# A change to a kernel

A Trainium2 kernel in Tile. Each change is traced through the code before it is run; then its result is given, and at the end why.

## The inputs

From the reference program:

~~~python
D_MODEL = 1024
BATCH = 1
SEQ = 1024
DEPTH = 1
DEC_BATCH = 8
DEC_SEQ = 8
PAST_LEN = 8192
PAGE_SIZE = 128
PLE_DIM = 256
NORM_EPS = 1e-6
GLA_HEADS = 4
GLA_DK = 64
GLA_DV = 128
GLA_KEY = GLA_HEADS * GLA_DK
GLA_VAL = GLA_HEADS * GLA_DV
GLA_GATE_RANK = 16
GLA_GATE_TEMP = 16.0
GLA_CHUNK = 16
GDN_HEADS = 4
GDN_DK = 128
GDN_DV = 128
GDN_KEY = GDN_HEADS * GDN_DK
GDN_VAL = GDN_HEADS * GDN_DV
GDN_CHUNK = 64
CONV_WIDTH = 4
CONV_CH = 2 * GDN_KEY + GDN_VAL
IN_SPLITS = (GLA_KEY, GLA_KEY, GLA_VAL, GLA_GATE_RANK, GLA_VAL,
             CONV_CH, GDN_HEADS, GDN_HEADS, GDN_VAL,
             D_MODEL, D_MODEL)
IN_COLS = sum(IN_SPLITS)
kernel_name = "hybrid_gla_gated_deltanet_decode_step"
_drawn_inputs = setup_inputs
def setup_inputs(seed: int = 0) -> dict:
    key = jax.random.key(seed)
    ks = jax.random.split(key, 24)
    f32 = jnp.float32
    nrm = lambda k, shape, scale: jax.random.normal(k, shape, f32) * scale
    dt = jnp.exp(jax.random.uniform(ks[12], (DEPTH, GDN_HEADS), f32,
                                    minval=float(np.log(1e-3)), maxval=float(np.log(1e-1))))
    return {
        "x_prompt": nrm(ks[0], (BATCH, SEQ, D_MODEL), 1.0),
        "x_sample": nrm(ks[1], (DEC_BATCH, DEC_SEQ, D_MODEL), 1.0),
        "state_gla": nrm(ks[2], (DEPTH, DEC_BATCH, GLA_HEADS, GLA_DK, GLA_DV), 0.5),
        "state_gdn": nrm(ks[3], (DEPTH, DEC_BATCH, GDN_HEADS, GDN_DK, GDN_DV), 0.5),
        "state_conv": nrm(ks[4], (DEPTH, DEC_BATCH, CONV_WIDTH - 1, CONV_CH), 1.0),
        "p_prompt": nrm(ks[5], (DEPTH, BATCH, SEQ, PLE_DIM), 1.0),
        "p_sample": nrm(ks[6], (DEPTH, DEC_BATCH, DEC_SEQ, PLE_DIM), 1.0),
        "norm_w": 1.0 + nrm(ks[7], (DEPTH, D_MODEL), 0.02),
        "w_in": nrm(ks[8], (DEPTH, D_MODEL, IN_COLS), D_MODEL ** -0.5),
        "w_gla_gate": nrm(ks[9], (DEPTH, GLA_GATE_RANK, GLA_KEY), GLA_GATE_RANK ** -0.5),
        "b_gla_gate": nrm(ks[10], (DEPTH, GLA_KEY), 0.1),
        "gla_norm_w": 1.0 + nrm(ks[11], (DEPTH, GLA_DV), 0.02),
        "conv_w": nrm(ks[13], (DEPTH, CONV_WIDTH, CONV_CH), CONV_WIDTH ** -0.5),
        "gdn_a_log": jnp.log(jax.random.uniform(ks[14], (DEPTH, GDN_HEADS), f32, minval=1.0, maxval=16.0)),
        "gdn_dt_bias": dt + jnp.log(-jnp.expm1(-dt)),
        "gdn_norm_w": 1.0 + nrm(ks[15], (DEPTH, GDN_DV), 0.02),
        "w_up_gla": nrm(ks[16], (DEPTH, GLA_VAL, D_MODEL), GLA_VAL ** -0.5),
        "w_up_gdn": nrm(ks[17], (DEPTH, GDN_VAL, D_MODEL), GDN_VAL ** -0.5),
        "w_out": nrm(ks[18], (DEPTH, D_MODEL, D_MODEL), D_MODEL ** -0.5),
        "w_ple_gate": nrm(ks[19], (DEPTH, D_MODEL, D_MODEL), D_MODEL ** -0.5),
        "w_ple": nrm(ks[20], (DEPTH, PLE_DIM, D_MODEL), PLE_DIM ** -0.5),
        "final_norm_w": 1.0 + nrm(ks[21], (D_MODEL,), 0.02),
    }
def setup_inputs(seed=0):
    import zlib
    import numpy as np
    out = dict(_drawn_inputs(seed))
    spreads = {}
    factors = {}
    for name, (base, spread) in spreads.items():
        noise = np.random.default_rng([zlib.crc32(name.encode()), seed]).standard_normal(out[name].shape)
        drawn = base * np.exp(spread * noise) if base else spread * noise
        out[name] = __import__('jax').numpy.asarray(drawn.astype(out[name].dtype))
    for name, factor in factors.items():
        out[name] = (out[name] * factor).astype(out[name].dtype)
    return out
~~~

## The kernel

This version passes the check below. Parts that the changes do not touch are left out, as marked.

~~~python
from contextlib import ExitStack
import numpy as np
import concourse.bass as bass
import concourse.tile as tile
from concourse import mybir
from concourse._compat import with_exitstack
F32 = mybir.dt.float32
F32R = mybir.dt.float32r
U8 = mybir.dt.uint8
AF = mybir.ActivationFunctionType
ALU = mybir.AluOpType
PSUM = bass.MemoryType.PSUM
DRAM = bass.MemoryType.DRAM
P = 128
NP = 1024
NS = 64
T = NP + NS
CH = [(0, 384), (384, 384), (768, 320)]
EPS = 1e-6
NBLK = 34
Y1, Y2 = 1, 1
NWARM = 4
UW, HW = 1116, 544
ORDER = "g0 g1 q0 k0 g2 q1 k1 v0 g3 a0 a1 q2 k2 v1 a2 a3 q3 k3 v2 g4 g5 v3 b0 b1 b2 b3"
C_ID, C_TRI, C_TRB, C_SEG, C_NEG, C_NGS, C_MKS, C_SCN, C_SEL = 0, 128, 256, 384, 512, 640, 704, 768, 832
C_N = 840
V_NW, V_BG, V_GLA, V_GDN, V_FW, V_CW = 0, 8, 10, 11, 12, 20
V_N = 68
B_Q, B_K, B_GDN, B_ZA, B_ZB, B_GA, B_GB = 0, 2, 4, 16, 20, 24, 32
# ... lines 30 to 46 left out
class _Side:
    def __init__(self, units, banks):
        self.free_units, self.free_banks = units, banks
        self.tasks, self.blocked = [], False
    def spawn(self, gen):
        self.tasks.append([gen, 0])
    def tick(self):
        moved = False
        self.blocked = False
        for t in list(self.tasks):
            if t[1] > 0:
                t[1] -= 1
# ... lines 59 to 65 left out
            except StopIteration:
                self.tasks.remove(t)
                moved = True
        return moved
    def until(self, cond):
        while not cond():
            assert self.tick(), "the side tasks wait for each other"
    def units(self, n):
        while self.free_units < n or self.blocked:
            self.blocked = True
            yield -1
        self.free_units -= n
    def banks(self, n):
        while self.free_banks < n:
            yield -1
        self.free_banks -= n
@with_exitstack
def tile_hybrid_step(ctx: ExitStack, tc: tile.TileContext, xT, pT, wmain, wv0, wv1, wup, wout, wpg, wpl, wgate,
# ... lines 84 to 86 left out
    NU, NB = 18, 5
    cp = ctx.enter_context(tc.tile_pool(name="cp", bufs=1))
    xp = ctx.enter_context(tc.tile_pool(name="xp", bufs=1))
    wp = ctx.enter_context(tc.tile_pool(name="wp", bufs=2))
    up = ctx.enter_context(tc.tile_pool(name="up", bufs=NU))
    mp = ctx.enter_context(tc.tile_pool(name="mp", bufs=8 - NB, space=PSUM))
    rp = ctx.enter_context(tc.tile_pool(name="rp", bufs=NB, space=PSUM))
    dp = ctx.enter_context(tc.tile_pool(name="dp", bufs=1, space=DRAM))
    rec = ExitStack()
    kp = rec.enter_context(tc.tile_pool(name="kp", bufs=1))
    sd = _Side(NU, NB)
    def unit(name, dt=F32):
        return up.tile([P, UW], dt, tag="u", name=name)
    def half(name):
        return kp.tile([P, HW], F32, tag="half", name=name, bufs=4)
    def small(name):
        return kp.tile([P, P], F32, tag="sm", name=name, bufs=8)
    def col(name, w=NS):
        return kp.tile([P, NS], F32, tag="col", name=name, bufs=12)[:, 0:w]
    def tiny(name, w=9):
        return kp.tile([P, 18], F32, tag="tiny", name=name, bufs=32)[:, 0:w]
    def wide(name):
        return up.tile([P, 384], F32, tag="wide", name=name, bufs=4)
    def xtile(name, c, dt=F32R):
        return xp.tile([P, 8, CH[c][1]], dt, tag=("xa", "xa", "xb")[c], name=name, bufs=(4, 4, 2)[c])
    def rps(name):
        return rp.tile([P, 512], F32, tag="rp", name=name)
    def mps(name):
        return mp.tile([P, 512], F32, tag="mp", name=name)
    def ufree(n=1):
        sd.free_units += n
    def bfree(n=1):
        sd.free_banks += n
    mm = nc.tensor.matmul
    V, A, G, PE = nc.vector, nc.scalar, nc.gpsimd, nc.tensor
    load = nc.sync.dma_start
    wlist, wready, wraw = [], [], []
    def w_load(raw=False):
        if wlist:
            src, n, w, hw = wlist.pop(0)
            wr = unit("wrv") if raw else wp.tile([P, 1088], F32, tag="wr", name="wr")
            wr = wr[:, :n * w].rearrange("p (k n) -> p k n", n=w)
            load(wr, src)
            wraw.append((wr, n, w, hw))
    def w_split(eng=None, more=True):
        if wraw:
            wr, n, w, hw = wraw.pop(0)
            wh, wl = hw(n, w)
            A.copy(wh, wr)
            (eng or G).tensor_tensor(wl, wr, wh.bitcast(F32), op=ALU.subtract)
            wready.append((wh, wl))
            if more:
                w_load()
    def w_next():
        if not wready:
            w_split()
        r = wready.pop(0)
        return r
    def hw_main(n, w):
        return tuple(wp.tile([P, 1024], F32R, tag=t, name=t)[:, :n * w].rearrange("p (k n) -> p k n", n=w)
                     for t in ("wh", "wl"))
    def hw_unit(n, w):
        return tuple(unit(t, F32R)[:, :n * w].rearrange("p (k n) -> p k n", n=w) for t in ("wvh", "wvl"))
    def after(ins, before):
        tc.add_manual_dep(ins, before.name, mybir.DependencyInfo(mybir.DependencyClass.NoSync, mybir.DependencyReason.DATA),
                          reason="order on the engine")
    ones = cp.tile([P, P], F32, tag="ones", name="ones")
    V.memset(ones, 1.0)
    eps_t = cp.tile([P, 4], F32, tag="eps", name="eps_t")
    V.memset(eps_t[:, 0:1], EPS)
    V.memset(eps_t[:, 1:2], 1.0)
    eps_c, one_c = eps_t[:, 0:1], eps_t[:, 1:2]
    pc = cp.tile([P, V_N], F32, tag="pc", name="pc")
    acts = nc.scalar.preload_act_table_set("natural_log_exp_and_others").ins
    xr = []
    def x_load(c):
        o, w = CH[c]
        gs = []
        for k0, n in (((0, 6), (6, 2)), ((0, 2), (2, 2), (4, 2), (6, 2)), ((0, 3), (3, 3), (6, 2)))[c]:
            if c == 0:
                t = xtile(f"xr{c}{k0}", 2, F32).rearrange("p k w -> p (k w)")
            else:
                t = unit(f"xr{c}{k0}")
            tv = t[:, :n * w].rearrange("p (k w) -> p k w", k=n)
            for i in range(0, n, 2):
                m = min(2, n - i)
                load(tv[:, i:i + m], xT[k0 + i:k0 + i + m, :, o:o + w].rearrange("k p w -> p k w"))
            gs += [tv[:, k] for k in range(n)]
        xr.append(gs)
    xh, xl, xs = [], [], []
    def x_stat(c):
        o, w = CH[c]
        ps = rps(f"ssx{c}")
        ac = None
        for k in range(8):
            sq = wide(f"sqx{c}{k}")
            if c < 2 and k % 2:
                G.tensor_tensor(sq[:, :w], xr[c][k], xr[c][k], op=ALU.mult)
            else:
                A.activation(sq[:, :w], xr[c][k], AF.Square)
            if ac is None:
                ac = sq
            else:
                V.tensor_tensor(ac[:, :w], ac[:, :w], sq[:, :w], op=ALU.add)
        mm(ps[:, :w], ones, ac[:, :w], start=True, stop=True)
        rs = wide(f"rsx{c}")[:, :w]
        A.activation(rs, ps[:, :w], AF.Ln, bias=eps_c, scale=1.0 / 1024)
        A.activation(rs, rs, AF.Exp, scale=-0.5)
        xs.append(rs)
        return ac
    def x_raw(c):
        h_, l_ = xtile(f"xh{c}", c), xtile(f"xl{c}", c)
        xh.append(h_)
        xl.append(l_)
        for k in range(8):
            nw = pc[:, V_NW + k:V_NW + k + 1]
            A.mul(h_[:, k], xr[c][k], nw)
            V.scalar_tensor_tensor(l_[:, k], xr[c][k], nw, h_[:, k].bitcast(F32), op0=ALU.mult, op1=ALU.subtract)
    def x_norm(c):
        if c == len(xh):
            xh.append(xtile(f"xh{c}", c))
            xl.append(xtile(f"xl{c}", c))
        h_, l_ = xh[c], xl[c]
        for k in range(8):
            xn = xr[c][k]
            V.scalar_tensor_tensor(xn, xn, pc[:, V_NW + k:V_NW + k + 1], xs[c], op0=ALU.mult, op1=ALU.mult)
            A.copy(h_[:, k], xn)
            (G if k % 2 else V).tensor_tensor(l_[:, k], xn, h_[:, k].bitcast(F32), op=ALU.subtract)
    def prod(ps, w, ws, base, hi, lo, n, size=6, lo_last=False):
        wh, wl = ws
        seq, late = [], []
        for k in range(n):
            seq += [(wh[:, base + k], hi(k)), (wh[:, base + k], lo(k))]
            (late if lo_last else seq).append((wl[:, base + k], hi(k)))
        seq += late
        for i, (l_, r_) in enumerate(seq):
            mm(ps[:, :w], l_, r_, start=i == 0, stop=i == len(seq) - 1)
            if i % size == size - 1 and i < len(seq) - 1:
                sd.tick()
    def xprod(ps, c, ws, hh, ll, lo_last=False):
        prod(ps, CH[c][1], ws, 0, lambda k: hh[c][:, k], lambda k: ll[c][:, k], 8, lo_last=lo_last)
    def in_block(evac, name, chunks=(0, 1, 2), ws=None, lo_last=False):
        if ws is None:
            ws = w_next()
            w_split()
        for c in chunks:
            o, w = CH[c]
            ps = mps(f"in{name}_{c}")
            xprod(ps, c, ws, xh, xl, lo_last)
            evac(c, ps, o, w)
            sd.tick()
        return ws
    wm = lambda b: (wmain[b], 8, P, hw_main)
    wlist += [wm(B_Q), wm(B_K)] + [(wv0[i], 4, 272, hw_unit) for i in range(2)]
    wlist += [(wv1[i], 4, 264, hw_unit) for i in range(2)] + [wm(B_Q + 1), wm(B_K + 1)]
    items = ORDER.split()
    base = {"q": B_GDN, "k": B_GDN + 1, "v": B_GDN + 2, "a": B_ZA, "b": B_ZB, "g": B_GA}
    wlist += [wm(base[i[0]] + (3 if i[0] in "qkv" else 1) * int(i[1])) for i in items]
    sd.free_units -= 9
    load(pc, pcols)
    w_load()
    x_load(0)
    w_load()
    wz = wide("wz")
    V.memset(wz, 0.0)
    ps = mps("wz")
    for i in range(NWARM):
        mm(ps[:, :384], ones, wz, start=True, stop=True)
    w_load(True)
    w_load(True)
    with tc.issue_after(acts):
        w_split(more=False)
        x_raw(0)
    x_load(1)
    w_split(more=False)
    ac0 = x_stat(0)
    x_load(2)
    K = kp.tile([P, C_N], F32, tag="K", name="K")
    ident = K[:, C_ID:C_ID + P]
    tri = K[:, C_TRI:C_TRI + P]
    load(K, cst)
    rw = kp.tile([P, 8], F32, tag="rw", name="rw")
    load(rw, rows.broadcast_to([P, 8]))
    wg = kp.tile([P, 256], F32, tag="wg", name="wg")
    G.memset(wg, 0.0)
    load(wg[0:16, :], wgate)
    mk = kp.tile([P, P], U8, tag="mk", name="mk")
    mks = kp.tile([P, NS], U8, tag="mks", name="mks")
    neg = K[:, C_NEG:C_NEG + P]
    negs = K[0:NS, C_NGS:C_NGS + NS]
    sel = K[:, C_SEL:C_SEL + 8]
    cw = kp.tile([P, 48], F32, tag="cw", name="cw")
    nwh = kp.tile([P, 2], F32, tag="nwh", name="nwh")
    nea = kp.tile([P, 4], F32, tag="nea", name="nea")
    cvp = kp.tile([P, 12, 3], F32, tag="cvp", name="cvp")
    cvs = kp.tile([P, 12, 24], F32, tag="cvs", name="cvs")
    mh = cp.tile([P, 9], F32, tag="mh", name="mh")
    qa, ka = [None] * 2, [None] * 2
    vr = [[None] * 2 for _ in range(2)]
    vrs = kp.tile([P, 2, P], F32, tag="vrs", name="vrs")
    ab = kp.tile([P, 9, 8], F32, tag="ab", name="ab")
    bs = [None] * 2
    gas = [None] * 3
    done = set()
    def q_ev(hp, rs=None):
        if rs is not None:
            return lambda c, ps, o, w: V.scalar_tensor_tensor(qa[hp][:, o:o + w], ps[:, :w], 0.125, rs,
                                                              op0=ALU.mult, op1=ALU.mult)
        return lambda c, ps, o, w: A.mul(qa[hp][:, o:o + w], ps[:, :w], 0.125)
    def k_ev(hp, rs=None):
        if rs is not None:
            return lambda c, ps, o, w: V.tensor_tensor(ka[hp][:, o:o + w], ps[:, :w], rs, op=ALU.mult)
        return lambda c, ps, o, w: A.copy(ka[hp][:, o:o + w], ps[:, :w])
    def v_tiles(hf, whs, tts, dup, rs=None):
        n = (272, 264)[hf]
        for tt in tts:
            c = tt // 3
            s = slice(P * (tt % 3), P * (tt % 3) + P)
            ps = mps(f"v{tt}_{hf}")
            for k in range(8):
                a_, b_ = whs[k // 4]
                a_, b_ = a_[:, k % 4, :], b_[:, k % 4, :]
                h_, l_ = (xh[c][:, k, s], xl[c][:, k, s]) if tt < 8 else (dup[0][:, k], dup[1][:, k])
                mm(ps[:, :n], h_, a_, start=k == 0, stop=False)
                mm(ps[:, :n], l_, a_, start=False, stop=False)
                mm(ps[:, :n], h_, b_, start=False, stop=k == 7)
                if k in (2, 5):
                    sd.tick()
            if rs is not None:
                A.mul(vr[hf][tt // 4][:, (tt % 4) * 256:(tt % 4) * 256 + 256], ps[:, :256], rs[:, tt:tt + 1])
                A.mul(gas[tt // 4][:, (tt % 4) * P:(tt % 4) * P + 16], ps[:, 256:272], rs[:, tt:tt + 1])
                sd.tick()
                continue
            if tt < 8:
                A.copy(vr[hf][tt // 4][:, (tt % 4) * 256:(tt % 4) * 256 + 256], ps[:, :256])
            else:
                A.copy(vrs[0:NS, hf], ps[0:NS, 0:P])
                A.copy(vrs[NS:P, hf], ps[NS:P, P:256])
            if hf == 0:
                V.tensor_copy(gas[tt // 4][:, (tt % 4) * P:(tt % 4) * P + 16], ps[:, 256:272])
            else:
                V.tensor_copy(ab[:, tt], ps[:, 256:264])
            sd.tick()
    def dup_x():
        dup = []
        for n_, t_ in (("h", xh[2]), ("l", xl[2])):
            d_ = unit(f"dup{n_}", F32R)[:, :NP].rearrange("p (k a n) -> p k a n", k=8, a=2)
            for a in range(2):
                A.copy(d_[:, :, a], t_[:, :, 256:320].bitcast(F32))
            dup.append(d_.rearrange("p k a n -> p k (a n)"))
        return dup
    def vrow(c, h):
        return vr[h // 2][c // 4][:, (c % 4) * 256 + (h % 2) * P:(c % 4) * 256 + (h % 2) * P + P]
    def gates():
        yield from sd.units(3)
        gat = unit("gat")
        for i in range(3):
            yield from sd.banks(1)
            n = 4 if i < 2 else 1
            ps = rps(f"gat{i}")
            for j in range(n):
                PE.transpose(ps[:, j * P:(j + 1) * P], gas[i][:, j * P:(j + 1) * P], ident)
            wd = n * P if i < 2 else NS
            V.tensor_copy(gat[:, i * 512:i * 512 + wd], ps[:, :wd])
            bfree()
            yield 1
        bs[0], bs[1] = unit("b0"), unit("b1")
        for hp in range(2):
            bg = pc[:, V_BG + hp:V_BG + hp + 1]
            for c, (o, w) in enumerate(CH):
                yield from sd.banks(1)
                ps = rps(f"gg{hp}{c}")
                mm(ps[:, :w], wg[:, hp * P:(hp + 1) * P], gat[:, o:o + w], start=True, stop=True)
                e = wide(f"ge{hp}{c}")
                A.activation(e[:, :w], ps[:, :w], AF.Abs, bias=bg)
                A.activation(e[:, :w], e[:, :w], AF.Exp, scale=-1.0)
                A.activation(e[:, :w], e[:, :w], AF.Ln, bias=one_c)
                m = wide(f"gm{hp}{c}")
                V.tensor_scalar(m[:, :w], ps[:, :w], bg, 0.0, op0=ALU.add, op1=ALU.min)
                bfree()
                yield 1
                V.tensor_tensor(bs[hp][:, o:o + w], m[:, :w], e[:, :w], op=ALU.subtract)
# ... lines 369 to 376 left out
    def sc(name):
        return kp.tile([P, 9, 4], F32, tag=name, name=name)
    gd, dcum, ed, ned, kdl, beta, cdec = (sc(n) for n in ("gd", "dcum", "ed", "ned", "kdl", "beta", "cdec"))
    sdec = kp.tile([P, 4, 8], F32, tag="sdec", name="sdec")
    def gdn_scalars():
        A.activation(nea, rw[:, 0:4], AF.Exp)
        V.tensor_scalar(nea, nea, -1.0, None, op0=ALU.mult)
        a3 = ab[:, :, 0:4]
# ... lines 385 to 387 left out
        A.activation(t1, t0, AF.Abs)
        A.activation(t1, t1, AF.Exp, scale=-1.0)
        A.activation(beta, ab[:, :, 4:8], AF.Exp, scale=-1.0)
        yield 1
        V.tensor_scalar(t2, t1, 2.0, None, op0=ALU.add)
        V.reciprocal(t2, t2)
        V.tensor_tensor(t1, t1, t2, op=ALU.mult)
        V.tensor_tensor(t2, t1, t1, op=ALU.mult)
# ... lines 396 to 399 left out
        V.scalar_tensor_tensor(t3, t3, 1.0, t1, op0=ALU.add, op1=ALU.mult)
        V.tensor_scalar(t0, t0, 0.0, None, op0=ALU.max)
        V.scalar_tensor_tensor(t3, t3, 2.0, t0, op0=ALU.mult, op1=ALU.add)
        V.tensor_tensor(gd, v3, nea.unsqueeze(1).broadcast_to([P, 9, 4]), op=ALU.mult)
        V.tensor_scalar(beta, beta, 1.0, None, op0=ALU.add)
# ... lines 405 to 408 left out
        yield 1
        yield from sd.banks(1)
        ps = rps("gds")
        mm(ps[:, 0:32], tri, gd[:, 0:8], start=True, stop=True)
        mm(ps[:, 32:36], K[:, C_TRB:C_TRB + P], gd[:, 8], start=True, stop=True)
        mm(ps[:, 64:96], ones, gd[:, 0:8], start=True, stop=True)
        mm(ps[:, 96:100], K[:, C_SEG:C_SEG + P], gd[:, 8], start=True, stop=True)
        mm(ps[:, 128:160], ones[0:NS], gsel[0:NS], start=True, stop=True)
        V.tensor_copy(dcum, ps[:, 0:36].rearrange("p (t h) -> p t h", h=4))
        A.activation(ed, dcum, AF.Exp)
        V.tensor_tensor(kdl, ps[:, 64:100].rearrange("p (t h) -> p t h", h=4), dcum, op=ALU.subtract)
        A.activation(cdec, ps[:, 64:100].rearrange("p (t h) -> p t h", h=4), AF.Exp)
        A.activation(sdec, ps[:, 128:160].rearrange("p (h b) -> p h b", b=8), AF.Exp)
        bfree()
        A.activation(kdl, kdl, AF.Exp)
        V.tensor_scalar(ned, ed, -1.0, None, op0=ALU.mult)
        yield 1
        yield from sd.banks(1)
        ps = rps("dT")
        PE.transpose(ps[0:36, 0:P], dcum.rearrange("p t h -> p (t h)"), ident)
        drow = small("drow")
        A.copy(drow[0:36], ps[0:36, 0:P])
        bfree()
        load(scr_d, drow[0:36])
        done.add("sc")
    oa, ob = [None] * 4, [None] * 4
    I16 = 1.0 / 16
    def rows_out(ps, tag, n, dst, wcol):
        ssq, rst, orow = tiny(f"ssq{tag}", 4), tiny(f"rst{tag}", 4), half(f"orow{tag}")
        for j in range(n):
            A.activation(orow[:, j * P:(j + 1) * P], ps[:, j * P:(j + 1) * P], AF.Square, accum_out=ssq[:, j:j + 1])
        V.tensor_scalar(ssq, ssq, 1.0 / 128, EPS, op0=ALU.mult, op1=ALU.add) if n == 4 else \
            V.tensor_scalar(ssq[:, :n], ssq[:, :n], 1.0 / 128, EPS, op0=ALU.mult, op1=ALU.add)
# ... lines 442 to 449 left out
        for s, d in dst(ps):
            A.mul(d, s, wcol)
        bfree()
    def gla(hp):
        resv["a"] = 3
        while f"b{hp}" not in done:
            yield 0
        q_, k_, b = qa[hp], ka[hp], bs[hp]
        bS = b[:, NP:T].rearrange("p (j n) -> p j n", n=8)
        qS, kS, keS = (col(f"{n}{hp}") for n in ("qS", "kS", "keS"))
        A.activation(qS, b[:, NP:T], AF.Exp, scale=I16)
        A.activation(kS, b[:, NP:T], AF.Exp, scale=-I16)
        V.tensor_tensor(keS.rearrange("p (j n) -> p j n", n=8), bS[:, :, 7:8].broadcast_to([P, 8, 8]), bS, op=ALU.subtract)
        A.activation(keS, keS, AF.Exp, scale=I16)
        dec = tiny(f"dec{hp}", 16)
        A.activation(dec[:, 0:8], b[:, :NP].rearrange("p (j n) -> p j n", n=P)[:, :, P - 1], AF.Exp, scale=I16)
        A.activation(dec[:, 8:16], bS[:, :, 7], AF.Exp, scale=I16)
        G.tensor_tensor(qS, qS, q_[:, NP:T], op=ALU.mult)
        G.tensor_tensor(kS, kS, k_[:, NP:T], op=ALU.mult)
# ... lines 469 to 473 left out
        for hf in range(2):
            t0 = 512 * hf
            def blk(t, n, o=t0):
                return t[:, o:o + 512].rearrange("p (j n) -> p j n", n=n)
# ... lines 478 to 520 left out
            QK, RS = unit(f"QK{hp}{hf}"), unit(f"RS{hp}{hf}")
# ... lines 522 to 587 left out
        ps = rps(f"attS{hp}")
# ... lines 589 to 620 left out
    gscr = {int(i[1]): dp.tile([P, T], F32, tag=f"gs{i}", name=f"gscr{i}") for i in items if i[0] == "g"}
    scr_a = [dp.tile([NBLK, 1024], F32, tag=f"scra{h}", name=f"scra{h}") for h in range(4)]
    scr_b = [dp.tile([NBLK, 1024], F32, tag=f"scrb{h}", name=f"scrb{h}") for h in range(4)]
    scr_d = dp.tile([36, P], F32, tag="scrd", name="scrd")
    scr_dv = scr_d.rearrange("(c h) t -> h c t", h=4)
    cb, sss, sks, resv = {}, {}, {}, {}
    def conv_in(kind, h):
# ... lines 628 to 631 left out
        R = unit(f"R{kind}{h}")
        S = R[:, 1027:1115].rearrange("p (b i) -> p b i", i=11)
        G.memset(R[:, 0:3], 0.0)
        load(S[:, :, 0:3], sconv[:, ci].rearrange("p (b i) -> p b i", i=3))
        def ev(c, ps, o, w):
            if c < 2:
                A.copy(R[:, 3 + o:3 + o + w], ps[:, :w])
            else:
                A.copy(R[:, 771:1027], ps[:, 0:256])
                A.copy(S[:, :, 3:11], ps[:, 256:320].rearrange("p (b i) -> p b i", i=8))
        in_block(ev, f"g{kind}{h}")
        sd.spawn(conv_rest(kind, h, R, S))
    def conv_rest(kind, h, R, S):
        ci = kind * 4 + h
        n = 1112
        D = unit(f"D{kind}{h}")
# ... lines 648 to 698 left out
        ps = rps(f"ssS{h}{i}")
# ... lines 700 to 708 left out
    def gdn(h):
# ... lines 710 to 735 left out
        G.tensor_tensor(rk, t, mh, op=ALU.pow)
        V.tensor_scalar(eq, ss[:, 9:18], 128 * EPS, 128 * EPS * EPS, op0=ALU.mult, op1=ALU.add)
        yield Y1
        V.tensor_tensor(sk, t, rk, op=ALU.mult)
# ... lines 740 to 747 left out
        for g in range(5):
            yield from sd.banks(1)
            ps = rps(f"kq{h}{g}")
            for c in range(2 * g, min(2 * g + 2, 9)):
# ... lines 752 to 759 left out
                V.scalar_tensor_tensor(Gm[0:m, s], ps[0:m, o + P:o + P + m], rk[0:m, c:c + 1], Gm[0:m, s],
                                       op0=ALU.mult, op1=ALU.mult)
            bfree()
            yield 0
        ATv = AT[:, :NP].rearrange("p (c t) -> p c t", t=P)
# ... lines 765 to 772 left out
        B = unit(f"B{h}")[0:NBLK, :1024]
# ... lines 774 to 777 left out
        for j in range(1, 31):
            n = 31 - j
            tm = kp.tile([NBLK, 256], F32, tag="tm", name="tm", bufs=1)
# ... lines 781 to 794 left out
        X, Z = (half(f"{n}{h}")[:, :512].rearrange("p (c n) -> p c n", n=64) for n in "XZ")
# ... lines 796 to 800 left out
        yield 2
        yield from sd.banks(1)
        ps = rps(f"z32{h}")
        zv = ps.rearrange("p (c n) -> p c n", n=64)
        for c in range(8):
# ... lines 806 to 808 left out
        for i in (32, 96):
            A.copy(Z[i:i + 32, :, 0:32], zv[i:i + 32, :, 0:32])
        bfree()
        yield 1
        yield from sd.banks(1)
        ps = rps(f"x32{h}")
        zv = ps.rearrange("p (c n) -> p c n", n=64)
        for c in range(8):
# ... lines 817 to 822 left out
        V.tensor_copy(X[32:64, :, 0:32], zv[32:64, :, 32:64])
        bfree()
        yield 1
        yield from sd.banks(1)
        ps = rps(f"z64{h}")
        zv = ps.rearrange("p (c n) -> p c n", n=64)
        for c in range(8):
            mm(zv[64:128, c], ATv[0:64, c, 64:128], X[0:64, c], start=True, stop=True)
        A.copy(Z[64:128], zv[64:128])
        bfree()
        yield 1
        yield from sd.banks(1)
        ps = rps(f"x64{h}")
        zv = ps.rearrange("p (c n) -> p c n", n=64)
        for c in range(8):
            mm(zv[0:64, c], Z[64:128, c], ATv[64:128, c, 64:128], start=True, stop=True)
        A.copy(ATv[0:64, :, 64:128], zv[0:64])
        bfree()
        while (2, h) not in cb:
            yield 0
        vt, v_s = cb[2, h]
        vtS, ktS = small(f"vtS{h}"), small(f"ktS{h}")
        yield from sd.banks(1)
        ps = rps(f"trS{h}")
        for i, srs, dst, s_ in ((0, v_s, vtS, sk), (1, k_s, ktS, kes)):
            PE.transpose(ps[0:NS, i * P:(i + 1) * P], srs, ident)
            V.tensor_scalar(dst[0:NS], ps[0:NS, i * P:(i + 1) * P], s_[0:NS, 8:9], None, op0=ALU.mult)
        bfree()
        sso = tiny(f"sso{h}")
        V.memset(sso, 1.0)
        os_ = small(f"os{h}")
        sd.spawn(gdn_sample(h, q_s, k_s, vtS, ktS, AT, Gm, brk, sso, os_))
        S = None
        for c in range(8):
            s = slice(c * P, (c + 1) * P)
            yield from sd.banks(1)
            ps = rps(f"ch{h}{c}")
            if c > 0:
                mm(ps[:, 0:P], k[:, s], S, start=True, stop=True)
# ... lines 862 to 872 left out
            Sn = kp.tile([P, P], F32, tag="S", name=f"S{h}{c}", bufs=3)
# ... lines 874 to 879 left out
            S = Sn
            A.activation(ps[:, 256:384], vt[:, s], AF.Square, accum_out=sso[:, c:c + 1])
            bfree()
            yield 0
        load(gdn_p[h], S)
        while f"smp{h}" not in done:
            yield 0
        ufree(5)
        V.scalar_tensor_tensor(sso, sso, 1.0 / 128, eq, op0=ALU.mult, op1=ALU.add)
        rst = tiny(f"rsto{h}")
        G.tensor_tensor(rst, sso, mh, op=ALU.pow)
        yield 2
        yield from sd.units(1)
        ob[h] = unit(f"ob{h}")
        for g in range(2):
            vg = vt[:, g * 512:(g + 1) * 512].rearrange("p (c v) -> p c v", v=P)
            V.tensor_tensor(vg, vg, rst[:, 4 * g:4 * g + 4].unsqueeze(2).broadcast_to([P, 4, P]), op=ALU.mult)
            yield 1
            yield from sd.banks(1)
            ps = rps(f"obT{h}{g}")
            for j in range(4):
                PE.transpose(ps[:, j * P:(j + 1) * P], vt[:, (4 * g + j) * P:(4 * g + j + 1) * P], ident)
            A.mul(ob[h][:, g * 512:(g + 1) * 512], ps, nwh[:, 1:2])
            bfree()
        hi = slice(NS, P)
        V.tensor_scalar(os_[hi], os_[hi], rst[hi, 8:9], None, op0=ALU.mult)
        yield 0
        yield from sd.banks(1)
        ps = rps(f"obS{h}")
        PE.transpose(ps[:, 0:NS], os_[hi], K[hi, C_ID + NS:C_ID + P])
        A.mul(ob[h][:, NP:T], ps[:, 0:NS], nwh[:, 1:2])
        bfree()
        ufree()
        done.add(f"ob{h}")
    def gdn_sample(h, q_s, k_s, vtS, ktS, AT, Gm, brk, sso, os_):
        S0 = [half(f"S0b{h}{g}")[:, :512] for g in range(2)]
        lo, hi = slice(0, NS), slice(NS, P)
        yield from sd.banks(1)
        ps = rps(f"sa{h}")
        for g in range(2):
            S0v = S0[g].rearrange("p (b v) -> p b v", v=P)
            load(S0v, sgdn[h, :, 4 * g:4 * g + 4])
            kq = half(f"kqm{h}{g}")
            G.memset(kq, 0.0)
            for i, src in ((0, k_s), (1, q_s)):
                V.tensor_copy(kq.rearrange("p (b x) -> p b x", x=136)[:, :, 64 * i + 32 * g:64 * i + 32 * g + 8],
                              src[:, 32 * g:32 * g + 32].rearrange("p (b i) -> p b i", i=8))
            yield 2
            for b_ in range(4):
                mm(ps[:, 0:P], kq[:, b_ * P:(b_ + 1) * P], S0v[:, b_], start=g == 0 and b_ == 0, stop=g == 1 and b_ == 3)
        V.scalar_tensor_tensor(vtS[lo], ps[lo, 0:P], ned[lo, 8, h:h + 1], vtS[lo], op0=ALU.mult, op1=ALU.add)
        qs = small(f"qsS{h}")
        A.mul(qs[hi], ps[hi, 0:P], ed[hi, 8, h:h + 1])
        yield 0
        mm(ps[lo, 256:384], AT[lo, NP:T], vtS[lo], start=True, stop=True)
        vn = small(f"vnS{h}")
        A.mul(vn[lo], ps[lo, 256:384], brk[lo, 8:9])
        yield 0
        mm(ps[hi, 384:512], Gm[lo, NP:T], vn[lo], start=True, stop=True)
        V.tensor_tensor(os_[hi], qs[hi], ps[hi, 384:512], op=ALU.add)
        A.activation(ps[hi, 256:384], os_[hi], AF.Square, accum_out=sso[hi, 8:9])
        bfree()
        for g in range(2):
            vb = half(f"vbb{h}{g}")[lo, :512]
            S0v = S0[g].rearrange("p (b v) -> p b v", v=P)
            G.tensor_tensor(vb.rearrange("p (b v) -> p b v", v=P), vn[lo].unsqueeze(1).broadcast_to([NS, 4, P]),
                            sel[lo, 4 * g:4 * g + 4].unsqueeze(2).broadcast_to([NS, 4, P]), op=ALU.mult)
            G.tensor_tensor(S0v, S0v, sdec[:, h, 4 * g:4 * g + 4].unsqueeze(2).broadcast_to([P, 4, P]), op=ALU.mult)
            yield 2
            yield from sd.banks(1)
            ps = rps(f"dSb{h}{g}")
            mm(ps, ktS[lo], vb, start=True, stop=True)
            V.tensor_tensor(S0[g], S0[g], ps, op=ALU.add)
            bfree()
            load(gdn_s[h, :, 4 * g:4 * g + 4], S0v)
        done.add(f"smp{h}")
    def take(n):
        sd.until(lambda: sd.free_units >= n)
        sd.free_units -= n
    take(2)
    qa[0], ka[0] = unit("qa0"), unit("ka0")
    wq, wk = w_next(), w_next()
    for i in range(3):
        gas[i] = half(f"ga{i}")
        G.memset(gas[i], 0.0)
    take(6)
    w_split(V)
    w_split()
    ufree(2)
    in_block(q_ev(0, xs[0]), "qa0", (0,), wq, True)
    ps = rps("ssr")
    for i in range(3):
        mm(ps[:, i:i + 1], ac0[:, i * P:(i + 1) * P], ones[:, 0:1], start=True, stop=True)
    rsr = tiny("rsr", 3)
    A.activation(rsr, ps[:, 0:3], AF.Ln, bias=eps_c, scale=1.0 / 1024)
    A.activation(rsr, rsr, AF.Exp, scale=-0.5)
    in_block(k_ev(0, xs[0]), "ka0", (0,), wk, True)
    vr[0] = [unit("vr00"), unit("vr01")]
    wv_h = [w_next(), w_next()]
    x_stat(1)
    v_tiles(0, wv_h, (0, 1, 2), None, rsr)
    x_norm(1)
    V.tensor_copy(mk, tri)
    V.tensor_copy(mks, K[:, C_MKS:C_MKS + NS])
    V.tensor_scalar(cw, pc[:, V_CW:V_CW + 48], 0.5, None, op0=ALU.mult)
    V.tensor_scalar(nwh, pc[:, V_GLA:V_GLA + 2], 0.5, None, op0=ALU.mult)
    V.memset(mh, -0.5)
    x_norm(0)
    in_block(q_ev(0), "qa0", (1,), wq)
    in_block(k_ev(0), "ka0", (1,), wk)
    ufree(4)
    x_stat(2)
    x_norm(2)
    v_tiles(0, wv_h, (3, 4, 5), None)
    in_block(q_ev(0), "qa0", (2,), wq)
    in_block(k_ev(0), "ka0", (2,), wk)
    ufree(3)
    w_split()
    w_split()
    take(2)
    dup = dup_x()
    v_tiles(0, wv_h, (6, 7, 8), dup)
    ufree(4)
    sd.spawn(gates())
    sd.spawn(gla(0))
    take(6)
    vr[1] = [unit("vr10"), unit("vr11")]
    wv_h = [w_next(), w_next()]
    w_split()
    w_split()
    v_tiles(1, wv_h, range(9), dup)
    ufree(6)
    sd.spawn(gdn_scalars())
    take(2)
    qa[1], ka[1] = unit("qa1"), unit("ka1")
    in_block(q_ev(1), "qa1")
    in_block(k_ev(1), "ka1")
    sd.spawn(gla(1))
    def z_block(name, o_):
        def ev(c, ps, o, w):
            t = wide(f"zt{name}{c}")
            A.activation(t[:, :w], ps[:, :w], AF.Tanh, scale=0.5)
            V.scalar_tensor_tensor(t[:, :w], t[:, :w], 1.0, ps[:, :w], op0=ALU.add, op1=ALU.mult)
            G.tensor_tensor(o_[:, o:o + w], o_[:, o:o + w], t[:, :w], op=ALU.mult)
        in_block(ev, name)
    def split_pairs(src, name, engs):
        hi, lo = [], []
        for i, s in enumerate(src):
            a, b = unit(f"{name}h{i}", F32R), unit(f"{name}l{i}", F32R)
            hi.append(a)
            lo.append(b)
        def chunk(c):
            o, w = CH[c]
            for i, (s, a, b) in enumerate(zip(src, hi, lo)):
                A.copy(a[:, o:o + w], s[:, o:o + w])
                engs[i % len(engs)].tensor_tensor(b[:, o:o + w], s[:, o:o + w], a[:, o:o + w].bitcast(F32), op=ALU.subtract)
        return hi, lo, chunk
    def gate_spill(m):
        def ev(c, ps, o, w):
            t = wide(f"gs{m}{c}")
            A.activation(t[:, :w], ps[:, :w], AF.Tanh, scale=0.5)
            load(gscr[m][:, o:o + w], t[:, :w])
        in_block(ev, f"gs{m}")
    def run_item(it):
        kind, n = it[0], int(it[1])
        if kind == "a":
            sd.until(lambda: f"gla{n // 2}" in done)
            z_block(f"za{n}", oa[n])
        elif kind == "b":
            sd.until(lambda: f"ob{n}" in done)
            z_block(f"zb{n}", ob[n])
        elif kind == "g":
            gate_spill(n)
        else:
            conv_in("qkv".index(kind), n)
            if kind == "k":
                sd.spawn(gdn(n))
    for it in items:
        run_item(it)
    sd.until(lambda: not sd.tasks)
    load(conv_p, cvp)
    load(conv_s, cvs)
    rec.close()
    lp = ctx.enter_context(tc.tile_pool(name="lp", bufs=1))
    def hw_up(n, w):
        return tuple(lp.tile([P, 512], F32R, tag=t, name=t, bufs=2).rearrange("p (k n) -> p k n", n=w)
                     for t in ("uh", "ul"))
    for br in range(2):
        for m in range(8):
            wlist += [wm((B_GA, B_GB)[br] + m)] if br or m not in gscr else []
            wlist += [(wup[8 * br + m], 4, P, hw_up)]
    wlist += [(wout[m], 8, P, hw_main) for m in range(8)]
    wlist += [(wpl[g], 8, P, lambda n, w: tuple(unit(t, F32R)[:, :n * w].rearrange("p (k n) -> p k n", n=w)
                                                for t in ("wplh", "wpll"))) for g in range(2)]
    wlist += [(wpg[m], 8, P, hw_main) for m in range(8)] * 2
    w_load()
    w_load()
    M = [None] * 8
    def branch(br, og, first, after=None):
        for m in range(8):
            spilled = not br and m in gscr
            while len(wready) < 2 - spilled:
                w_split()
            ws = None if spilled else w_next()
            us = w_next()
            if first:
                M[m] = unit(f"M{m}") if m < 6 else lp.tile([P, UW], F32, tag="M", name=f"M{m}", bufs=2)
            for c, (o, w) in enumerate(CH):
                if spilled:
                    t = lp.tile([P, 384], F32, tag="gt", name=f"gt{br}{m}{c}", bufs=3)
                    load(t[:, :w], gscr[m][:, o:o + w])
                else:
                    pg = mps(f"pg{br}{m}{c}")
                    xprod(pg, c, ws, xh, xl)
                    t = wide(f"gt{br}{m}{c}")
                    A.activation(t[:, :w], pg[:, :w], AF.Tanh, scale=0.5)
                if c == 0 or c == 1 and not spilled:
                    w_split()
                py = mps(f"py{br}{m}{c}")
                prod(py, w, us, 0, lambda k: og[0][k][:, o:o + w], lambda k: og[1][k][:, o:o + w], 4)
                d = M[m][:, o:o + w]
                if first:
# ... lines 1102 to 1107 left out
    def x_splitter(src, name):
        hh, ll = [], []
        def chunk(c):
            o, w = CH[c]
            a, b = xtile(f"{name}h{c}", c), xtile(f"{name}l{c}", c)
            hh.append(a)
            ll.append(b)
            for m in range(8):
                s = src[m][:, o:o + w]
                A.copy(a[:, m], s)
                (V, G, V)[m % 3].tensor_tensor(b[:, m], s, a[:, m].bitcast(F32), op=ALU.subtract)
        return hh, ll, chunk
# ... lines 1120 to 1128 left out
    H = [None] * 8
    Hh, Hl, chunk = x_splitter(H, "H")
    xres = []
    for m in range(8):
        xres.append(unit(f"xres{m}"))
        load(xres[m][:, :T], xT[m])
        if m > 1:
            xres[m - 2] = None
        ws = w_next()
        w_split()
        H[m] = unit(f"H{m}")
        for c, (o, w) in enumerate(CH):
            ps = mps(f"ho{m}{c}")
            xprod(ps, c, ws, Mh, Ml)
# ... lines 1143 to 1145 left out
        if m == 3:
            pr = []
            for k in range(2):
                t = unit(f"pr{k}")
                load(t[:, :T], pT[k])
                pr.append(t)
            ph, pl, pchunk = split_pairs(pr, "p", (G, V))
        if 3 < m < 7:
            pchunk(m - 4)
    wps = [w_next() for _ in range(2)]
    last = None
    for cs in ((0, 1), (2,)):
        acc = {c: lp.tile([P, 384], F32, tag="acc", name=f"acc{c}", bufs=3) for c in cs}
        for m in range(8):
            ws = w_next()
            w_split()
            fw = pc[:, V_FW + m:V_FW + m + 1]
            for c in cs:
                o, w = CH[c]
                hi, lo = (lambda k: ph[k][:, o:o + w]), (lambda k: pl[k][:, o:o + w])
                d = H[m][:, o:o + w]
                t, s = wide(f"et{m}{c}")[:, :w], wide(f"es{m}{c}")[:, :w]
                pg, pp = mps(f"eg{m}{c}"), mps(f"ep{m}{c}")
                if m < 7:
                    xprod(pg, c, ws, Hh, Hl)
                    prod(pp, w, wps[m // 4], 2 * (m % 4), hi, lo, 2)
                    th = A.activation(t, pg[:, :w], AF.Tanh, scale=0.5).ins
                    if last is not None:
                        after(th, last)
                        last = None
                    V.scalar_tensor_tensor(t, t, 1.0, pp[:, :w], op0=ALU.add, op1=ALU.mult)
                    V.scalar_tensor_tensor(d, t, 0.5, d, op0=ALU.mult, op1=ALU.add)
                    if m == 0:
                        A.activation(acc[c][:, :w], d, AF.Square)
                    else:
                        A.activation(s, d, AF.Square)
                        V.tensor_tensor(acc[c][:, :w], acc[c][:, :w], s, op=ALU.add)
                    A.mul(d, d, fw)
# ... lines 1184 to 1186 left out
                hs = [slice(i * n, i * n + n) for i in range(2)]
                ss = [rps(f"ssy{c}{i}") for i in range(2)]
                for i, r in enumerate(hs):
                    mm(ss[i][:, :n], ones, acc[c][:, r], start=True, stop=False)
                A.mul(s, pp[:, :w], 0.5)
                xprod(pg, c, ws, Hh, Hl)
                for i, r in enumerate(hs):
                    th = A.activation(t[:, r], pg[:, r], AF.Tanh, scale=0.5).ins
                    V.scalar_tensor_tensor(t[:, r], t[:, r], 1.0, s[:, r], op0=ALU.add, op1=ALU.mult)
                    V.tensor_tensor(d[:, r], d[:, r], t[:, r], op=ALU.add)
                    V.tensor_tensor(s[:, r], d[:, r], d[:, r], op=ALU.mult)
                    mm(ss[i][:, :n], ones, s[:, r], start=False, stop=True)
                acts = nc.scalar.preload_act_table_set("natural_log_exp_and_others").ins
                after(acts, th)
                if last is not None:
                    after(acts, last)
                rs = wide(f"rsy{c}")
                for i, r in enumerate(hs):
                    after(A.activation(rs[:, r], ss[i][:, :n], AF.Ln, bias=eps_c, scale=1.0 / 1024).ins, acts)
# ... lines 1206 to 1221 left out
    q_a, k_a, v_a, g_a, z_a, qkv, a_b, b_b, z_b, ga, gb = (w[:, cut[n]:cut[n + 1]] for n in range(11))
    def blocks(m):
        k, n = m.shape
        return m.reshape(k // P, P, n // P, P).transpose(2, 1, 0, 3)
    gdn = blocks(qkv).reshape(3, 4, P, 8, P).transpose(1, 0, 2, 3, 4).reshape(12, P, 8, P)
    wmain = np.concatenate([blocks(q_a), blocks(k_a), gdn, blocks(z_a), blocks(z_b), blocks(ga), blocks(gb)], 0)
    def vcols(m):
        return m.reshape(2, 4, P, -1).transpose(0, 2, 1, 3)
# ... lines 1230 to 1245 left out
_OUTS = [("yT", (8, P, T)), ("gla_p", (2, P, P)), ("gdn_p", (4, P, P)), ("conv_p", (P, 12, 3)),
         ("gla_s", (2, P, 8, P)), ("gdn_s", (4, P, 8, P)), ("conv_s", (P, 12, 24))]
def _results(g):
    y = g["yT"].reshape(1024, T).T
    return (
        np.ascontiguousarray(y[:NP]).reshape(1, NP, 1024),
        np.ascontiguousarray(y[NP:]).reshape(8, 8, 1024),
        g["gla_p"].reshape(1, 1, 4, 64, P),
        g["gdn_p"].reshape(1, 1, 4, P, P),
        np.ascontiguousarray(g["conv_p"].transpose(2, 1, 0)).reshape(1, 1, 3, 1536),
        np.ascontiguousarray(g["gla_s"].transpose(2, 0, 1, 3)).reshape(1, 8, 4, 64, P),
        np.ascontiguousarray(g["gdn_s"].transpose(2, 0, 1, 3)).reshape(1, 8, 4, P, P),
        np.ascontiguousarray(g["conv_s"].reshape(P, 12, 8, 3).transpose(2, 3, 1, 0)).reshape(1, 8, 3, 1536),
    )
def kernel(**inputs):
# ... lines 1261 to 1264 left out
    for name, a in _layout(inputs).items():
        a = np.ascontiguousarray(a)
        arrays[f"in_{name}"] = a
        args.append(nc.dram_tensor(f"in_{name}", a.shape, mybir.dt.from_np(a.dtype), kind="ExternalInput").ap())
    for name, shape in _OUTS:
        args.append(nc.dram_tensor(f"out_{name}", shape, F32, kind="ExternalOutput").ap())
# ... lines 1271 to 1275 left out
~~~

## The check

Each version is built for the chip and then run in the instruction-level simulator with its race detector on. The run must end, and the outputs must be finite and agree with the reference within bounds. A version can fail by a data race, a semaphore race, a deadlock, NaN or inf, wrong values, a read of memory that it has not written, or a refusal by the build. The simulator fills memory that was never written with NaN and refuses most reads of bytes that still belong to an earlier tile. Tile gives a tile its slot at its first write; tiles of one tag take their slots in the order in which the code first writes them, while other ready work may be reordered; a deadlock over slots is found when the kernel is built.

## Change 1, to the kernel above

~~~diff
--- before.py
+++ after.py
@@ -173,27 +173,38 @@
                 load(tv[:, i:i + m], xT[k0 + i:k0 + i + m, :, o:o + w].rearrange("k p w -> p k w"))
             gs += [tv[:, k] for k in range(n)]
         xr.append(gs)
-    xh, xl, xs = [], [], []
-    def x_stat(c):
-        o, w = CH[c]
+    xh, xl, xs, xac = [], [], {}, {}
+    def x_sq(c, ks, pool=()):
+        w = CH[c][1]
+        for k in ks:
+            sq = wide(f"sqx{c}{k}")[:, :w]
+            if k in pool:
+                G.tensor_tensor(sq, xr[c][k], xr[c][k], op=ALU.mult)
+            else:
+                A.activation(sq, xr[c][k], AF.Square)
+            if c not in xac:
+                xac[c] = sq
+            else:
+                V.tensor_tensor(xac[c], xac[c], sq, op=ALU.add)
+    def x_rs(c, n=0):
+        yield n
+        w = CH[c][1]
+        rs = xs[c]
+        yield from sd.banks(1)
         ps = rps(f"ssx{c}")
-        ac = None
-        for k in range(8):
-            sq = wide(f"sqx{c}{k}")
-            if c < 2 and k % 2:
-                G.tensor_tensor(sq[:, :w], xr[c][k], xr[c][k], op=ALU.mult)
-            else:
-                A.activation(sq[:, :w], xr[c][k], AF.Square)
-            if ac is None:
-                ac = sq
-            else:
-                V.tensor_tensor(ac[:, :w], ac[:, :w], sq[:, :w], op=ALU.add)
-        mm(ps[:, :w], ones, ac[:, :w], start=True, stop=True)
-        rs = wide(f"rsx{c}")[:, :w]
+        mm(ps[:, :w], ones, xac[c], start=True, stop=True)
+        if c == 0:
+            yield from sd.banks(1)
+            pr = rps("ssr")
+            for i in range(3):
+                mm(pr[:, i:i + 1], xac[c][:, i * P:(i + 1) * P], ones[:, 0:1], start=True, stop=True)
         A.activation(rs, ps[:, :w], AF.Ln, bias=eps_c, scale=1.0 / 1024)
         A.activation(rs, rs, AF.Exp, scale=-0.5)
-        xs.append(rs)
-        return ac
+        bfree()
+        if c == 0:
+            A.activation(rsr, pr[:, 0:3], AF.Ln, bias=eps_c, scale=1.0 / 1024)
+            A.activation(rsr, rsr, AF.Exp, scale=-0.5)
+            bfree()
     def x_raw(c):
         h_, l_ = xtile(f"xh{c}", c), xtile(f"xl{c}", c)
         xh.append(h_)
@@ -258,8 +269,9 @@
         w_split(more=False)
         x_raw(0)
     x_load(1)
+    x_sq(0, range(5), (0, 1, 2))
     w_split(more=False)
-    ac0 = x_stat(0)
+    x_sq(0, range(5, 8))
     x_load(2)
     K = kp.tile([P, C_N], F32, tag="K", name="K")
     ident = K[:, C_ID:C_ID + P]
@@ -959,25 +971,25 @@
     take(2)
     qa[0], ka[0] = unit("qa0"), unit("ka0")
     wq, wk = w_next(), w_next()
-    for i in range(3):
-        gas[i] = half(f"ga{i}")
-        G.memset(gas[i], 0.0)
     take(6)
     w_split(V)
     w_split()
     ufree(2)
+    wv_h = [w_next(), w_next()]
+    rsr = tiny("rsr", 3)
+    xs[0] = wide("rsx0")
     in_block(q_ev(0, xs[0]), "qa0", (0,), wq, True)
-    ps = rps("ssr")
+    sd.spawn(x_rs(0, 1))
+    x_sq(1, range(8), (1, 3, 5))
+    in_block(k_ev(0, xs[0]), "ka0", (0,), wk, True)
     for i in range(3):
-        mm(ps[:, i:i + 1], ac0[:, i * P:(i + 1) * P], ones[:, 0:1], start=True, stop=True)
-    rsr = tiny("rsr", 3)
-    A.activation(rsr, ps[:, 0:3], AF.Ln, bias=eps_c, scale=1.0 / 1024)
-    A.activation(rsr, rsr, AF.Exp, scale=-0.5)
-    in_block(k_ev(0, xs[0]), "ka0", (0,), wk, True)
+        gas[i] = half(f"ga{i}")
+        G.memset(gas[i], 0.0)
     vr[0] = [unit("vr00"), unit("vr01")]
-    wv_h = [w_next(), w_next()]
-    x_stat(1)
+    xs[1] = wide("rsx1")
+    sd.spawn(x_rs(1, 4))
     v_tiles(0, wv_h, (0, 1, 2), None, rsr)
+    sd.until(lambda: not sd.tasks)
     x_norm(1)
     V.tensor_copy(mk, tri)
     V.tensor_copy(mks, K[:, C_MKS:C_MKS + NS])
@@ -988,9 +1000,12 @@
     in_block(q_ev(0), "qa0", (1,), wq)
     in_block(k_ev(0), "ka0", (1,), wk)
     ufree(4)
-    x_stat(2)
+    x_sq(2, range(8))
+    xs[2] = wide("rsx2")[:, :320]
+    sd.spawn(x_rs(2, 4))
+    v_tiles(0, wv_h, (3, 4, 5), None)
+    sd.until(lambda: not sd.tasks)
     x_norm(2)
-    v_tiles(0, wv_h, (3, 4, 5), None)
     in_block(q_ev(0), "qa0", (2,), wq)
     in_block(k_ev(0), "ka0", (2,), wk)
     ufree(3)
~~~

### Trace

1. Hunks, in order.
 - `xs` becomes a dict and `xac` is new. `x_stat` splits into `x_sq` (squares on G or A, sums on V, tag `wide`, 4 slots) and the generator `x_rs` (tag `rp` banks, writes `xs[c]` and, for c = 0, `rsr`).
 - In the prologue, `x_stat(0)` becomes `x_sq(0, range(5), (0, 1, 2))` before the second `w_split(more=False)`, and `x_sq(0, range(5, 8))` after it.
 - In the main part, the `gas` memsets move after the k block, `wv_h` moves up, `rsr = tiny("rsr", 3)` and `xs[0] = wide("rsx0")` are made before the q block, and `sd.spawn(x_rs(0, 1))` comes after it. `x_sq(1, ...)` sits between the q and k blocks.
 - `xs[1]` is made and `x_rs(1, 4)` spawned before `v_tiles(0, wv_h, (0, 1, 2), None, rsr)`, with a drain after it.
 - The third chunk gets `x_sq(2, range(8))`, `xs[2]`, a spawn of `x_rs(2, 4)`, `v_tiles` for 3, 4, 5 moved before `x_norm(2)`, and a drain.

2. `x_sq` operands. `G.tensor_tensor(sq, xr[c][k], xr[c][k], op=ALU.mult)` reads and writes SBUF only, so GpSimd is never given PSUM. `xac[c]` is the k = 0 tile cut to `w`. For c = 0 the two calls cover k = 0..4 and 5..7, eight squares in all, and the second call finds `c` in `xac` and adds. Each chunk's `xr` was loaded by `x_load(c)` earlier in the code: `x_load(0)` before `x_sq(0)`, `x_load(1)` and `x_load(2)` well before the other two. Closed.

3. Weights. Is `wready` long enough for the moved `wv_h = [w_next(), w_next()]`? The two `w_split(more=False)` calls give wq and wk, which the earlier `w_next` pair pops. `w_split(V)` and `w_split()` then add the two `wv0` halves. `in_block` with `ws` given pops and splits nothing. The moved pop takes the same two entries.

4. Who writes `xs[0]` before its first read? The lines are `xs[0] = wide("rsx0")`, then `in_block(q_ev(0, xs[0]), "qa0", (0,), wq, True)`, then `sd.spawn(x_rs(0, 1))`. `wide` only calls `up.tile(...)`, which writes nothing. The only writers are in `x_rs`: `A.activation(rs, ps[:, :w], AF.Ln, ...)` and the `AF.Exp` after it.

5. The q block by hand. `chunks=(0,)`, so there is one trip: `ps = mps("inqa0_0")`, then `xprod` with 24 matmuls and `sd.tick()` after i = 5, 11 and 17 (i = 23 is excluded as the last). `evac(0, ps, 0, 384)` then issues `V.scalar_tensor_tensor(qa[0][:, 0:384], ps[:, :384], 0.125, xs[0], ...)`.

6. Could one of those ticks run the writer? A tick walks `self.tasks`. Nothing was spawned earlier in the executed code: the first printed top-level spawn is the `x_rs(0, 1)` that follows this block. The generator does not yet exist, so the three ticks and the one after `evac` find no task. The body of `tick` is partly left out, but a task not yet appended cannot be run from it.

7. So the Vector instruction that evacuates q reads 384 columns of `rsx0` ahead, in program order, of any write to that tile. Tile derives dependencies from the traced order, so the later Ln and Exp become writers after a reader; nothing makes the read wait for them. Previously `x_stat(0)` wrote `rsx0` in the prologue, before this block. With a slot given at first write, the read has no valid bytes: the region is unwritten or still holds an earlier `wide` tile such as `wz` or a square.

8. The k block. `x_rs(0, 1)` is spawned before it and has three ticks in `xprod` before `evac`. The first enters the generator and yields 1; if the delay is spent on the second, the third runs to the end, as `sd.banks(1)` twice meets 5 free banks. On that reading k's `evac` and the later `rsr` read find written data. The exact delay accounting rests partly on left-out lines of `tick`. Only q's read is certainly early.

9. `wide` slots. Around `x_sq(1)` the tiles held are `sqx00` (as `xac[0]`), `sqx10` (as `xac[1]`), and rotating squares; `rsx0` is held until `x_norm(0)`. That is three held tiles plus one rotating slot out of four, so the squares serialise but can advance, and `sqx00` goes after the two sets of matmuls in `x_rs(0)`. No slot cycle shows, apart from the ill-formed `rsx0`.

10. PSUM. `ssx0` and `ssr` are two `rp` tiles of five slots, each given one bank through `sd.banks(1)` and returned by `bfree()`. The three `ssr` columns are separate `start=True, stop=True` matmuls at disjoint columns. The Trainium skill says on its PSUM page that such a start clears bits over the bank, not data, so the finished columns stay.

11. Later chunks. `xs[1]` and `xs[2]` are made, their tasks spawned, and `sd.until(lambda: not sd.tasks)` finishes both before `x_norm(1)` and `x_norm(2)` read them. `v_tiles` for 3..5 reads `xh[1]`, ready after `x_norm(1)`. `xs[2]` is cut to 320, matching chunk 2. The `gas` memsets still precede the first `v_tiles` writes. These close.

12. Weighing. One fault is certain on every schedule: q's chunk 0 evacuation reads `rsx0` before its only writer is created. The simulator refuses most reads of unwritten or foreign bytes, so a read of memory never written for that tile is the first expected failure.

Verdict before the run: it reads memory that it has not written, or goes out of bounds (chance of passing: 3 in 100).

### Result

The version read memory that it had not written, or went out of bounds.

~~~text
RuntimeError: Attempt to read data for sbuf tensor rsx0_227 (id: 67) accessed memory that's potentially conflicting with
  - sqx15_268 (line 109, id: 73)
~~~

## Trying a fix

Steps 4 to 7 found it: q's evacuation reads `rsx0`, the message's `rsx0_227` (id 67), before `x_rs(0, 1)` exists to write it. The bytes read conflict with `sqx15_268` (id 73, line 109), the k = 5 square of `x_sq(1, ...)`, whose tag `wide` they share.

~~~diff
--- before.py
+++ after.py
@@ -979,6 +979,6 @@
     rsr = tiny("rsr", 3)
     xs[0] = wide("rsx0")
+    sd.spawn(x_rs(0))
     in_block(q_ev(0, xs[0]), "qa0", (0,), wq, True)
-    sd.spawn(x_rs(0, 1))
     x_sq(1, range(8), (1, 3, 5))
     in_block(k_ev(0, xs[0]), "ka0", (0,), wk, True)
~~~

Three ticks precede q's evacuation. With delay 0 the first enters the task and the second finds two of five banks, then writes `rsx0` and `rsr`; one tick is spare. Delay 1 would likely need all three. `rsx0` and `sqx10` then hold two of four `wide` slots while the chunk 1 squares rotate. Chunks 1 and 2 already drain before their reads. The left-out lines of `tick` and a hidden second fault are the risks. Chance of passing: 88 in 100.

The patched version passed the check.

The pass confirms that the moved spawn puts the write of `rsx0` before both evacuations; on a chip it was not run. It cures the fault and keeps the split. It gives up some lateness: the sums' matmuls now stand among q's 24. That the delay of 0 leaves a spare tick rests on left-out lines of `tick`, and was not tested apart from the move. By the traced order, spawning the task and draining before the q block would also do, at the cost of that interleaving; that was not run.

## Why change 1 failed

A dependency follows the traced order, so a read traced first never waits for a later write; that is Tile's dependency tracking, and `wide` itself writes nothing. Before the change `x_stat(0)` wrote the scale in the prologue, ahead of the q block. A chip would be harmed too: q's first 384 columns would be scaled by foreign bytes (not run).

The trace in hindsight. The forecast of the trace was right, and steps 4 to 7 decided it. Step 7 left open whether the bytes were unwritten or held an earlier tile, "such as `wz` or a square"; the message names a square, though one that stands after the read in the code.

One count is false. Step 9 has `rsx0` among the tiles held around `x_sq(1)`, but a tile takes its slot at its first write, and no tick falls between the spawn and the end of `x_sq(1)`. In the failing version `rsx0` is thus first written after all eight squares: two tiles are held there and two slots rotate. The message agrees, since a tile held through those squares could not share bytes with one of them.

Step 8 rested on left-out lines of `tick` for the delay, and said so; the runs do not settle whether k's own read would have been in time, since the patched version starts the task a block earlier. Step 9 found no slot cycle, and the patched version, which keeps these tiles but writes `rsx0` before the squares of chunk 1, shows none in its own order. No second fault showed.

To carry over. When a computation is moved from straight code into a spawned generator, check that every consumer of its result is traced after the part of the generator that writes it, not merely after the result's tile was created.
